# A change to a kernel

A Trainium2 kernel in raw Bass. Each change is traced through the code before it is run; then its result is given, and at the end why.

## The inputs

From the reference program:

~~~python
D_MODEL = 1024
BATCH = 1
SEQ = 512
DEPTH = 1
HEAD_DIM = 64
N_HEADS_SB = 8
N_HEADS_DIL = 8
D_SB = N_HEADS_SB * HEAD_DIM
D_DIL = N_HEADS_DIL * HEAD_DIM
D_MIX = D_SB + D_DIL
D_FF = 2816
DIL_CONFIGS = ((128, 1), (512, 4), (2048, 16))
BLOCK = 128
N_BUCKETS = 32
MAX_DISTANCE = 2048
N_MOD = 9
EPS = 1e-6
NEG_INF = -1e30
kernel_name = 'hybrid_stickbreak_dilated_macaron_adaln'
_drawn_inputs = setup_inputs
def setup_inputs(seed: int = 0) -> dict:
    key = jax.random.key(seed)
    ks = jax.random.split(key, 20)
    f32 = jnp.float32
    def nrm(k, shape, scale):
        return jax.random.normal(k, shape, f32) * scale
    def gain(k, shape):
        return 1.0 + 0.05 * jax.random.normal(k, shape, f32)
    L, D = DEPTH, D_MODEL
    return {
        'x': nrm(ks[0], (BATCH, SEQ, D), 1.0),
        'c': nrm(ks[1], (BATCH, D), 1.0),
        'w_ada': nrm(ks[2], (L, D, N_MOD * D), 0.5 * D ** -0.5),
        'b_ada': nrm(ks[3], (L, N_MOD * D), 0.02),
        'g_ffn1': gain(ks[4], (L, D)),
        'w1_gate': nrm(ks[5], (L, D, D_FF), D ** -0.5),
        'w1_up': nrm(ks[6], (L, D, D_FF), D ** -0.5),
        'w1_down': nrm(ks[7], (L, D_FF, D), D_FF ** -0.5),
        'g_mix': gain(ks[8], (L, D)),
        'w_in': nrm(ks[9], (L, D, 3 * D_MIX), D ** -0.5),
        'g_sb_out': gain(ks[10], (L, N_HEADS_SB, HEAD_DIM)),
        'g_dil_out': gain(ks[11], (L, N_HEADS_DIL, HEAD_DIM)),
        'w_out': nrm(ks[12], (L, D_MIX, D), D_MIX ** -0.5),
        'rel_bias': nrm(ks[13], (N_BUCKETS, N_HEADS_DIL), 0.5),
        'g_ffn2': gain(ks[14], (L, D)),
        'w2_gate': nrm(ks[15], (L, D, D_FF), D ** -0.5),
        'w2_up': nrm(ks[16], (L, D, D_FF), D ** -0.5),
        'w2_down': nrm(ks[17], (L, D_FF, D), D_FF ** -0.5),
        'g_final': gain(ks[18], (D,)),
    }
def setup_inputs(seed=0):
    import zlib
    import numpy as np
    out = dict(_drawn_inputs(seed))
    spreads = {}
    factors = {'g_ffn1': 7.683, 'g_mix': 3.881, 'g_sb_out': 26.643, 'g_dil_out': 26.973, 'g_ffn2': 7.951}
    for name, (base, spread) in spreads.items():
        noise = np.random.default_rng([zlib.crc32(name.encode()), seed]).standard_normal(out[name].shape)
        drawn = base * np.exp(spread * noise) if base else spread * noise
        out[name] = jnp.asarray(drawn.astype(out[name].dtype))
    for name, factor in factors.items():
        out[name] = (out[name] * factor).astype(out[name].dtype)
    return out
~~~

## The kernel

This version passes the check below. Parts that the changes do not touch are left out, as marked.

~~~python
import numpy as np
import concourse.bass as bass
from concourse import mybir
from contextlib import ExitStack
SEQ, D, D_FF, DH = 512, 1024, 2816, 64
P = 128
KC = D // P
FC = D_FF // P
NB = SEQ // P
PAIRS = 8
N_SB = 4
D_GRP = 512
EPS = 1e-6
NEG = -1e30
PACK = sum(SEQ - P * j for j in range(NB))
# ... lines 16 to 20 left out
def build(nc, x, c, w_ada, b_ada, g_ffn1, w1_gate, w1_up, w1_down, g_mix, w_in, g_sb_out, g_dil_out, w_out,
# ... lines 22 to 27 left out
    with ctx:
        def sb(name, shape, dt=f32):
            return ctx.enter_context(nc.sbuf_tensor(name, shape, dt))
        def sem(name):
            return ctx.enter_context(nc.semaphore(name))
        xT = sb("xT", [P, KC * SEQ])
        hh = sb("hh", [P, KC, SEQ], f32r)
        hl = sb("hl", [P, KC, SEQ], f32r)
# ... lines 36 to 43 left out
        ones = sb("ones", [P, P])
# ... lines 45 to 49 left out
        eps = sb("eps", [P, 2])
# ... lines 51 to 56 left out
        def place(name, shape, dt=f32):
            size = 4 * int(np.prod(shape[1:]))
            assert at[0] + size <= 4 * ARENA
            at[0] += size
            return nc.alloc_sbuf_tensor_at(name, shape, dt, offset=arena_at + at[0] - size)
# ... lines 62 to 69 left out
        guh = place("guh", [P, FC * SEQ], f32r)
        gul = place("gul", [P, FC * SEQ], f32r)
        at[0] = 0
        oTh = place("oTh", [P, PAIRS * SEQ], f32r)
        oTl = place("oTl", [P, PAIRS * SEQ], f32r)
        qh, ql = place("qh", [P, SEQ], f32r), place("ql", [P, SEQ], f32r)
        kh, kl = place("kh", [P, SEQ], f32r), place("kl", [P, SEQ], f32r)
        vsb = place("vsb", [P, SEQ])
# ... lines 78 to 85 stand in the diff
        at[0] = 0
        o_nat = place("o_nat", [P, NB, D])
        sil = [tmp[:, 0, :], tmp[:, 1, :]]
        gut = [tmp[:, 2, :], tmp[:, 3, :]]
        ssum = tmp[:, 4, :]
        adaf = ada[:, :, :].rearrange("p t n -> p (t n)")
        tbl = [adaf[:, SEQ * n:SEQ * n + SEQ] for n in range(2)]
        ident_r, ntri, nones, negm = (maskr[:, n, :] for n in range(4))
        ps = ctx.enter_context(nc.psum_tensor("ps", [P, 8, SEQ], f32))
        def bank(n):
            return ps[:, n, :]
# ... lines 97 to 102 stand in the diff
        OFF = [0, 512, 896, 1152]
        PB = [(0, 0), (1, 0), (2, 0), (2, 256)]
        WID = [SEQ - P * j for j in range(NB)]
        by_token = bank(B_P).rearrange("p (b e n) -> p b e n", b=NB, e=2)
# ... lines 107 to 115 left out
        slots = {}
        for name, o, n in (("A", 0, SLOT), ("B", SLOT, SLOT), ("q", 0, 1024), ("k", 1024, 1024), ("v", 2048, 1024)):
            slots[name] = dict(raw=w_raw[:, o:o + n], hi=w_hi[:, o:o + n], lo=w_lo[:, o:o + n],
                               loaded=sem(f"s_loaded_{name}"), his=sem(f"s_hi_{name}"),
                               split=sem(f"s_split_{name}"))
        s_sq, s_ssum, s_stat, s_ln, s_rstd = (sem(n) for n in ("s_sq", "s_ssum", "s_stat", "s_ln", "s_rstd"))
        s_t, s_h, s_hh, s_hl = (sem(n) for n in ("s_t", "s_h", "s_hh", "s_hl"))
        s_gate, s_sil, s_up, s_gu, s_guh, s_gul = (sem(n) for n in ("s_gate", "s_sil", "s_up", "s_gu", "s_guh", "s_gul"))
        s_half, s_y, s_xn = sem("s_half"), sem("s_y"), sem("s_xn")
        s_pq, s_qh, s_qr, s_pk, s_kh, s_kr = (sem(n) for n in ("s_pq", "s_qh", "s_qr", "s_pk", "s_kh", "s_kr"))
        s_pv, s_vsb, s_vt, s_vh, s_vr, s_vz = (sem(n) for n in ("s_pv", "s_vsb", "s_vt", "s_vh", "s_vr", "s_vz"))
        s_s, s_abs, s_e, s_l, s_sp, s_sph, s_spl = (sem(n) for n in ("s_s", "s_abs", "s_e", "s_l", "s_sp", "s_sph", "s_spl"))
        s_tr, s_w, s_wh, s_wlo = (sem(n) for n in ("s_tr", "s_w", "s_wh", "s_wlo"))
        s_avh = sem("s_avh")
        s_tbl = [sem("s_tbl0"), sem("s_tbl1")]
        s_zt, s_nm, s_ex, s_rd, s_pn = (sem(n) for n in ("s_zt", "s_nm", "s_ex", "s_rd", "s_pn"))
        s_osq, s_ost, s_oln, s_ors, s_ot, s_oh, s_ol = (
            sem(n) for n in ("s_osq", "s_ost", "s_oln", "s_ors", "s_ot", "s_oh", "s_ol"))
        s_copies, s_ident = sem("s_copies"), sem("s_ident")
        s_fy, s_ft, s_fo, s_out = sem("s_fy"), sem("s_ft"), sem("s_fo"), sem("s_out")
        N_FFN1, N_DOWN1, N_OUT, N_FFN2, N_DOWN2 = 0, 11, 19, 21, 32
# ... lines 137 to 140 left out
        Y_OUT, Y_FFN2 = KC, 2 * KC
        def X(ch):
            return xT[:, SEQ * ch:SEQ * ch + SEQ]
        def part(t, n):
            return t[:, OFF[n]:OFF[n] + WID[n]]
        block = ctx.enter_context(nc.Block())
        @block.sync
        def _(sp):
# ... lines 149 to 231 left out
        def _(pool):
            pool.sem_inc(s_adah, 1)
            pool.sem_inc(s_adap, 1)
            nc.gpsimd.memset(rel[:], 1.0).then_inc(s_rel1, 1)
            nc.gpsimd.memset(ones[:], 1.0).then_inc(s_ones, 1)
            nc.gpsimd.memset(eps[:, 0:1], EPS).then_inc(s_eps, 1)
            nc.gpsimd.memset(eps[:, 1:2], 1.0).then_inc(s_eps, 1)
            tt = nc.gpsimd.tensor_tensor
# ... lines 240 to 242 left out
            for n, b in enumerate(ADA_POOL):
# ... lines 244 to 247 left out
                tt(a[:, 0:4, :], a[:, 0:4, :], a[:, 4:8, :], ALU.add).then_inc(s_adax, 1)
                pool.wait_ge(s_adax, 2 * n + 2)
                tt(a[:, 0:2, :], a[:, 0:2, :], a[:, 2:4, :], ALU.add).then_inc(s_sump, 1)
            with pool.Fori(0, ADA_LOOP // 2) as i:
                for r in range(2):
                    n = 2 * i + r
                    acc = ada_acc[:, r, :]
                    for e in range(2):
# ... lines 256 to 259 left out
                        tt(a[:, 0:2, :], a[:, 0:2, :], a[:, 2:4, :], ALU.add).then_inc(s_adac, 1)
                        pool.wait_ge(s_adac, 5 * n + 2 * e + 2)
                        if e == 0:
                            pool.wait_ge(s_adam, n + 1)
                            tt(acc, a[:, 0, :], a[:, 1, :], ALU.add).then_inc(s_adah, 1)
                    tt(a[:, 0, :], a[:, 0, :], a[:, 1, :], ALU.add).then_inc(s_adac, 1)
# ... lines 266 to 282 stand in the diff
            def hi(name, n):
                s = slots[name]
                act.wait_ge(s["loaded"], 16 * n + 16)
                fn(s["hi"], s["raw"], ACT.Copy).then_inc(s["his"], 1)
# ... lines 287 to 297 left out
            act.sem_inc(s_sil, 2)
            act.sem_inc(s_oln, 1)
            act.wait_ge(s_masks, 16)
            fn(ident[:], maskf[:], ACT.Copy).then_inc(s_ident, 1)
            act.wait_ge(s_eps, 2)
            act.wait_ge(s_vecs, 1)
            fn(csil[:], vecs[:, 72:80], ACT.Silu).then_inc(s_csil, 1)
# ... lines 305 to 311 left out
            for ch in range(KC):
                act.wait_ge(s_xt, ch + 1)
                fn(X(ch), bank(ch % 2), ACT.Copy).then_inc(s_xev, 1)
            act.wait_ge(s_brow, 1)
            fn(brow[0:8, 0:512], ps[0:8, 2, :], ACT.Copy).then_inc(s_browc, 1)
            fn(brow[0:8, 512:640], ps[0:8, 3, 0:128], ACT.Copy).then_inc(s_browc, 1)
# ... lines 318 to 343 left out
            def square(k, ch, buf):
                act.wait_ge(s_xn, KC * (k - 1) + ch + 3)
                act.wait_ge(s_ssum, 9 * (k - 1) + ch)
                fn(gut[buf], xT[:, ds(ch * SEQ, SEQ)], ACT.Square).then_inc(s_sq, 1)
            def ffn(f, n0, n1):
# ... lines 349 to 351 left out
                with act.Fori(0, GB) as i:
                    j0 = 2 * i + FC * f
                    for r in range(2):
                        act.wait_ge(s_gate, j0 + r + 1)
                        act.wait_ge(s_gu, j0 + r + 1)
                        fn(sil[r], bank(r), ACT.Silu).then_inc(s_sil, 1)
                    hi("A", n0 + i + 1)
                    for r in range(2):
                        act.wait_ge(s_gu, j0 + r + 3)
                        fn(guh[:, ds(i * 1024 + SEQ * r, SEQ)], gut[r], ACT.Copy).then_inc(s_guh, 1)
                    hi("B", n0 + i + 1)
                def down(m, r, last):
# ... lines 364 to 367 left out
                    if not last:
                        hi("B", n1 + m + 1)
                with act.Fori(0, 3) as i:
# ... lines 371 to 373 left out
                down(7, 1, True)
            hi("A", N_FFN1)
            ffn(0, N_FFN1, N_DOWN1)
            def evac_q(p):
                act.wait_ge(s_pq, p + 1)
                fn(qh[:], bank(B_P), ACT.Copy, scale=DH ** -0.5).then_inc(s_qh, 1)
            def evac_k(p, b=B_P):
                act.wait_ge(s_pk, p + 1)
                fn(kh[:], bank(b), ACT.Copy).then_inc(s_kh, 1)
# ... lines 383 to 388 stand in the diff
                act.wait_ge(s_abs, h + 1)
# ... lines 390 to 403 stand in the diff
                    last = fn(part(E[r], n), part(E[r], n), ACT.Exp, bias=stats[:, r, 1, n:n + 1],
# ... lines 405 to 443 stand in the diff
                hi(name, 0)
            act.wait_ge(s_stat, 1)
            act.dma_start(maskm[:], masks.rearrange("m p n -> p m n")).then_inc(s_masks, 16)
            modulated(1)
            act.wait_ge(s_masks, 32)
# ... lines 449 to 473 stand in the diff
                act.wait_ge(s_ft, ch + 1)
                fn(o_nat[:, :, P * ch:P * ch + P], bank(ch % 2).rearrange("p (b n) -> p b n", b=NB),
                   ACT.Copy).then_inc(s_fo, 1)
        @block.vector
        def _(dve):
            tt, stt = nc.vector.tensor_tensor, nc.vector.scalar_tensor_tensor
            def lo(name, n):
                s = slots[name]
                dve.wait_ge(s["his"], n + 1)
                tt(s["lo"], s["raw"], s["hi"].bitcast(f32), ALU.subtract).then_inc(s["split"], 1)
            for s in slots.values():
                dve.sem_inc(s["split"], 1)
            dve.sem_inc(s_xn, 2)
            dve.sem_inc(s_gu, 2)
            dve.sem_inc(s_wlo, 2)
            dve.sem_inc(s_ot, 1)
            dve.sem_inc(s_modv, 1)
            dve.wait_ge(s_vect, 1)
            nc.vector.tensor_copy(vecs[:], ps[:, 4, 0:120]).then_inc(s_vecs, 1)
            for b in range(NB):
# ... lines 494 to 496 left out
                nc.vector.tensor_scalar(diag[:, b % 2, :], ident[:], sumsq[:, b:b + 1], None, ALU.mult).then_inc(s_diag, 1)
            def add_squares(k, ch, buf):
                dve.wait_ge(s_sq, KC * (k - 1) + ch + 1)
                dve.wait_ge(s_ssum, 9 * (k - 1) + ch + 1)
                tt(ssum, ssum, gut[buf], ALU.add).then_inc(s_ssum, 1)
            def ada_first(n):
                dve.wait_ge(s_adav, n + 1)
                a = ada0[ADA_DVE[n]][:, :, :, :].rearrange("p t m n -> p t (m n)")
                tt(a[:, 0:4, :], a[:, 0:4, :], a[:, 4:8, :], ALU.add).then_inc(s_sumv, 1)
                dve.wait_ge(s_sumv, 2 * n + 1)
                tt(a[:, 0:2, :], a[:, 0:2, :], a[:, 2:4, :], ALU.add).then_inc(s_sumv, 1)
            def mod_first(ch):
                dve.wait_ge(s_mod0, ch + 1)
                tt(mod[:, ch:ch + KC + 1:KC], ps[:, B_MOD0[ch % 3], 0:2], vecs[:, ch:ch + KC + 1:KC], ALU.add).then_inc(s_modv0, 1)
                dve.wait_ge(s_modv0, ch + 1)
                stt(amp[:, ch:ch + 1], mod[:, KC + ch:KC + ch + 1], 1.0, vecs[:, 80 + ch:81 + ch], ALU.add, ALU.mult).then_inc(s_amp0, 1)
                dve.wait_ge(s_amp0, ch + 1)
            def ada_vec(n, col):
                dve.wait_ge(s_adam, n + 3)
                o = 2 * ADA_FIRST + 2 * n
                tt(mod[:, ds(o, 2)], ps[:, B_MOD, col:col + 2], vecs[:, ds(o, 2)], ALU.add).then_inc(s_modv, 1)
            def amplitude(k, count):
                stt(amp[:, KC * k:KC * k + KC], mod[:, 24 * k + 8:24 * k + 16], 1.0, vecs[:, 80 + 8 * k:88 + 8 * k],
                    ALU.add, ALU.mult).then_inc(s_amp, 1)
                dve.wait_ge(s_amp, count)
            def gate_of(k, factor, count):
                nc.vector.tensor_scalar(hgate[:, KC * k:KC * k + KC], mod[:, 24 * k + 16:24 * k + 24], factor, None,
                                        ALU.mult).then_inc(s_amp, 1)
                dve.wait_ge(s_amp, count)
            def modulated(k):
                dve.wait_ge(s_rstd, k + 1)
                def h_lo(ch):
                    dve.wait_ge(s_hh, KC * k + ch + 1)
                    tt(hl[:, ch, :], sil[ch % 2], hh[:, ch, :].bitcast(f32), ALU.subtract).then_inc(s_hl, 1)
                for ch in range(KC):
# ... lines 532 to 534 left out
                    tt(gut[ch % 2], X(ch), ssum, ALU.mult).then_inc(s_t, 1)
                    dve.wait_ge(s_t, KC * k + ch + 1)
                    nc.vector.tensor_scalar(sil[ch % 2], gut[ch % 2], amp[:, KC * k + ch:KC * k + ch + 1],
                                            mod[:, 24 * k + ch:24 * k + ch + 1], ALU.mult, ALU.add).then_inc(s_h, 1)
# ... lines 539 to 541 left out
                        h_lo(ch)
                    elif ch >= 1:
                        h_lo(ch - 1)
# ... lines 545 to 555 stand in the diff
                dve.wait_ge(s_browd, 16)
                with dve.Fori(0, GB) as i:
                    j0 = 2 * i + FC * f
                    lo("A", n0 + i + 1)
                    if f == 0:
                        ada_vec(2 * i, 0)
                    for r in range(2):
                        dve.wait_ge(s_sil, j0 + r + 3)
                        dve.wait_ge(s_up, j0 + r + 1)
                        tt(gut[r], sil[r], bank(2 + r), ALU.mult).then_inc(s_gu, 1)
                        dve.wait_ge(s_guh, j0 + r + 1)
                        o = i * 1024 + SEQ * r
                        tt(gul[:, ds(o, SEQ)], gut[r], guh[:, ds(o, SEQ)].bitcast(f32), ALU.subtract).then_inc(s_gul, 1)
                    lo("B", n0 + i + 1)
                    if f == 0:
                        ada_vec(2 * i + 1, 2)
                if f == 0:
                    dve.wait_ge(s_modv, 2 * GB + 1)
                    gate_of(0, 0.5, 1)
# ... lines 575 to 581 stand in the diff
                    for r in range(2):
                        down(2 * i + r, r, False)
                        if f == 0:
                            ada_vec(2 * i + r + 2 * GB, 4 * r)
                down(6, 0, False)
                down(7, 1, True)
            lo("A", N_FFN1)
            ffn(0, N_FFN1, N_DOWN1)
            def q_lo(p):
                dve.wait_ge(s_qh, p + 1)
                stt(ql[:], bank(B_P), DH ** -0.5, qh[:].bitcast(f32), ALU.mult, ALU.subtract).then_inc(s_qr, 1)
            def k_lo(p, b=B_P):
                dve.wait_ge(s_kh, p + 1)
                tt(kl[:], bank(b), kh[:].bitcast(f32), ALU.subtract).then_inc(s_kr, 1)
            def v_lo(p):
                dve.wait_ge(s_vh, p + 1)
                tt(vpl[:, :, 0:3:2, :], by_token, vph[:, :, 0:3:2, :].bitcast(f32), ALU.subtract).then_inc(s_vr, 1)
            def stick_abs(h, r):
                dve.wait_ge(s_s, h + 1)
                for e, z in two(E[r], B_Z[r]):
                    last = nc.vector.tensor_scalar(e.bitcast(i32), z.bitcast(i32), 0x7FFFFFFF, None, ALU.bitwise_and)
                last.then_inc(s_abs, 1)
            def stick_softplus(h, r):
                dve.wait_ge(s_l, h + 1)
# ... lines 606 to 614 stand in the diff
                nc.vector.memset(carrier[:], 0.0)
                for n in range(NB):
                    b, o = PB[n]
                    last = nc.vector.tensor_tensor_reduce(
                        out=part(E[r], n), in0=ps[:, B_Z[r] + b, o:o + WID[n]], in1=tbl[r][:, P * n:SEQ],
                        scale=1.0, scalar=-3.0e38, op0=ALU.add, op1=ALU.max, accum_out=stats[:, r, 0, n:n + 1])
                last.then_inc(s_zt, 1)
                dve.wait_ge(s_zt, h - H0 + 1)
                nc.vector.tensor_scalar(stats[:, r, 1, :], stats[:, r, 0, :], -1.0, None, ALU.mult).then_inc(s_nm, 1)
            def dil_normal(h, r):
                dve.wait_ge(s_ex, h - H0 + 1)
                nc.vector.reciprocal(stats[:, r, 3, :], stats[:, r, 2, :]).then_inc(s_rd, 1)
                dve.wait_ge(s_rd, h - H0 + 1)
                for n in range(NB):
                    last = nc.vector.tensor_scalar(part(E[r], n), part(E[r], n), stats[:, r, 3, n:n + 1], None, ALU.mult)
# ... lines 630 to 671 stand in the diff
            amplitude(2, 4)
            gate_of(2, 0.5, 5)
            modulated(1)
# ... lines 675 to 697 stand in the diff
                if ch >= 2:
                    dve.wait_ge(s_ft, ch - 1)
                stt(sil[ch % 2], X(ch), vecs[:, 104 + ch:105 + ch], ssum, ALU.mult, ALU.mult).then_inc(s_fy, 1)
        @block.tensor
        def _(pe):
            mm = nc.tensor.matmul
            def product(dst, w_h, w_l, a_h, a_l, start, stop):
                mm(dst, w_h, a_h, start=start, stop=False, skip_group_check=True)
                mm(dst, w_h, a_l, start=False, stop=False, skip_group_check=True)
                return mm(dst, w_l, a_h, start=False, stop=stop, skip_group_check=True)
            def tile(name, t, cols, col):
# ... lines 709 to 716 stand in the diff
            nc.tensor.transpose(ps[:, 4, 0:120], rows[0:120, :], ident[0:120, 0:120]).then_inc(s_vect, 1)
            pe.wait_ge(s_ones, 1)
            for b in range(NB):
                pe.wait_ge(s_diag, b + 1)
                mm(ps[:, B_ST, P * b:P * b + P], ones[:], diag[:, b % 2, :], start=True, stop=True).then_inc(s_bcast, 1)
# ... lines 722 to 730 left out
            mm(ps[0:8, 3, 0:128], rel[0:33, 0:8], oneh[0:33, 512:640], start=True, stop=True).then_inc(s_brow, 1)
            def stat(k):
                pe.wait_ge(s_ssum, 9 * k)
                mm(bank(B_ST), ones[:], ssum, start=True, stop=True).then_inc(s_stat, 1)
# ... lines 735 to 746 left out
            def ada_block(n, r, col):
                pe.wait_ge(s_adap, n + 2)
                pe.wait_ge(s_modv, n + 1)
                for e in range(2):
                    last = mm(ps[:, B_MOD, col + e:col + e + 1], ada_acc[:, r, P * e:P * e + P], ones[:, 0:1],
# ... lines 752 to 757 stand in the diff
                for k in range(KC):
                    if f == 0 and k == 0:
                        pe.wait_ge(s_browc, 2)
                        modulation_first(0)
                        modulation_first(1)
# ... lines 763 to 774 stand in the diff
                    ada_block(1, 1, 2)
                with pe.Fori(1, GB) as i:
                    j0 = 2 * i + FC * f
                    for name, free, done, b0 in (("A", s_sil, s_gate, 0), ("B", s_gu, s_up, 2)):
                        pe.wait_ge(slots[name]["split"], n0 + i + 2)
                        for r in range(2):
                            pe.wait_ge(free, j0 + r + 1)
                            for k in range(KC):
                                w_h, w_l = tile(name, k, 256, P * r)
                                last = product(bank(b0 + r), w_h, w_l, hh[:, k, :], hl[:, k, :], k == 0, k == KC - 1)
                            last.then_inc(done, 1)
# ... lines 786 to 788 left out
                def down(m, r):
                    pe.wait_ge(s_xn, m + Y_FFN2 * f + 1)
                    for n, name in enumerate("AB"):
                        pe.wait_ge(slots[name]["split"], n1 + m + 2)
                        pe.wait_ge(s_gul, FC * f + 11 * n + 11)
                        for k in range(11):
                            w_h, w_l = tile(name, k, P, 0)
# ... lines 796 to 800 left out
                    last.then_inc(s_y, 1)
                with pe.Fori(0, ADA_DOWN // 2) as i:
# ... lines 803 to 805 left out
                            ada_block(2 * i + r + 2 * GB, r, 4 * r)
                down(6, 0)
# ... lines 808 to 819 stand in the diff
                for b in range(NB):
                    last = nc.tensor.transpose(ps[:, B_P, P * b:P * b + P], vsb[:, P * b:P * b + P], ident[:])
                last.then_inc(s_vt, 1)
            def stick_scores(h, r):
                f = slice(DH * r, DH * r + DH)
                for j in range(NB):
                    b, o = PB[j]
                    dst = ps[:, B_Z[r] + b, o:o + WID[j]]
                    keys, queries = slice(P * j, P * j + P), slice(P * j, SEQ)
                    product(dst, kh[f, keys], kl[f, keys], qh[f, queries], ql[f, queries], j < 3, False)
                    last = mm(ps[:, B_Z[r] + b, o:o + P], ident_r, negm, start=False, stop=True, skip_group_check=True)
                last.then_inc(s_s, 1)
            def stick_suffix(h, r):
                pe.wait_ge(s_spl, h + 1)
                for j in range(NB):
# ... lines 835 to 841 stand in the diff
            def dil_scores(h, r):
                f = slice(DH * r, DH * r + DH)
                for n in range(NB):
                    b, o = PB[n]
                    i = NB - 1 - n
                    qs, keys = slice(P * i, P * i + P), slice(0, WID[n])
                    last = product(ps[:, B_Z[r] + b, o:o + WID[n]], qh[f, qs], ql[f, qs], kh[f, keys], kl[f, keys],
                                   n < 3, True)
                last.then_inc(s_s, 1)
            def dil_transpose(h, r):
                pe.wait_ge(s_pn, h - H0 + 1)
                for i in range(NB):
                    for j in range(i + 1):
                        b, o = PB[j]
                        src = E[r][:, OFF[NB - 1 - i] + P * j:OFF[NB - 1 - i] + P * j + P]
                        o += P * (i - j)
                        last = nc.tensor.transpose(ps[:, B_Z[r] + b, o:o + P], src, ident[:])
                last.then_inc(s_tr, 1)
            def attend(h, r):
# ... lines 861 to 893 stand in the diff
                pe.wait_ge(s_hl, KC + k + 1)
                for name, b, done in (("q", B_P, s_pq), ("k", B_O, s_pk), ("v", B_Z[0], s_pv)):
                    w_h, w_l = tile(name, k, P, 0)
                    last = product(bank(b), w_h, w_l, hh[:, k, :], hl[:, k, :], k == 0, k == KC - 1)
                    if k == KC - 1:
                        last.then_inc(done, 1)
# ... lines 900 to 922 stand in the diff
                pe.wait_ge(s_fy, ch + 1)
                if ch >= 2:
                    pe.wait_ge(s_fo, ch - 1)
                for b in range(NB):
                    last = nc.tensor.transpose(ps[:, ch % 2, P * b:P * b + P], sil[ch % 2][:, P * b:P * b + P], ident[:])
# ... lines 928 to 967 left out
~~~

## The check

Each version is built for the chip and then run in the instruction-level simulator with its race detector on. The run must end, and the outputs must be finite and agree with the reference within bounds. A version can fail by a data race, a semaphore race, a deadlock, NaN or inf, wrong values, a read of memory that it has not written, or a refusal by the build. The simulator fills memory that was never written with NaN and refuses most reads of bytes that still belong to an earlier tile.

## Change 1, to the kernel above

~~~diff
--- before.py
+++ after.py
@@ -78,8 +78,8 @@
         vph = place("vph", [P, NB, 3, DH], f32r)
         vpl = place("vpl", [P, NB, 3, DH], f32r)
         E = [place("E0", [P, PACK]), place("E1", [P, PACK])]
-        sph, spl = place("sph", [P, PACK], f32r), place("spl", [P, PACK], f32r)
-        wth, wtl = place("wth", [P, PACK], f32r), place("wtl", [P, PACK], f32r)
+        mh = [place("mh0", [P, PACK], f32r), place("mh1", [P, PACK], f32r)]
+        ml = [place("ml0", [P, PACK], f32r), place("ml1", [P, PACK], f32r)]
         maskm = place("maskm", [P, 5, P])
         maskr = place("maskr", [P, 4, P], f32r)
         halves = maskm[:, 4, :]
@@ -97,6 +97,7 @@
         B_Y, B_MOD, B_ST = (4, 5), 6, 7
         B_MOD0 = (4, 5, 6)
         B_Z, B_O, B_P = (0, 3), 6, 7
+        B_OUT = (7, 0, 1, 2, 4, 5, 3, 6)
         def two(ap, b0):
             return [(ap[:, 0:512], bank(b0)),
                     (ap[:, 512:1280].rearrange("p (b n) -> p b n", b=2), ps[:, b0 + 1:b0 + 3, 0:384])]
@@ -266,17 +267,18 @@
                     pool.wait_ge(s_adac, 5 * n + 5)
                     pool.wait_ge(s_adah, n + 2)
                     tt(acc, acc, a[:, 0, :], ALU.add).then_inc(s_adap, 1)
-            pool.wait_ge(s_hl, 2 * KC)
+            def lo(name, p):
+                s = slots[name]
+                pool.wait_ge(s["his"], p + 1)
+                tt(s["lo"], s["raw"], s["hi"].bitcast(f32), ALU.subtract).then_inc(s["split"], 1)
+            for name in "qkv":
+                lo(name, 0)
+            pool.wait_ge(s_stat, 1)
             nc.gpsimd.memset(vph[:].bitcast(f32), 0.0).then_inc(s_vz, 1)
             nc.gpsimd.memset(vpl[:].bitcast(f32), 0.0).then_inc(s_vz, 1)
-            with pool.Fori(0, N_SB) as p:
-                for r in range(2):
-                    h = 2 * p + r
-                    pool.wait_ge(s_sp, h + 1)
-                    pool.wait_ge(s_tr, h + 1)
-                    nc.gpsimd.tensor_tensor(sph[:], E[r][:], ones[:, 0:1].broadcast_to([P, PACK]), ALU.mult).then_inc(s_sph, 1)
-                    pool.wait_ge(s_sph, h + 1)
-                    nc.gpsimd.tensor_tensor(spl[:], E[r][:], sph[:].bitcast(f32), ALU.subtract).then_inc(s_spl, 1)
+            with pool.Fori(1, PAIRS) as p:
+                for name in "qkv":
+                    lo(name, p)
         @block.scalar
         def _(act):
             fn = nc.scalar.activation
@@ -383,6 +385,7 @@
             def evac_v(p, b=B_P):
                 act.wait_ge(s_pv, p + 1)
                 fn(vsb[:], bank(b), ACT.Copy).then_inc(s_vsb, 1)
+            def evac_values(p):
                 act.wait_ge(s_vt, p + 1)
                 fn(vph[:, :, 0:3:2, :], by_token, ACT.Copy).then_inc(s_vh, 1)
             def stick_softplus(h, r):
@@ -390,14 +393,16 @@
                 fn(E[r][:], E[r][:], ACT.Exp, scale=-1.0).then_inc(s_e, 1)
                 act.wait_ge(s_e, h + 1)
                 fn(E[r][:], E[r][:], ACT.Ln, bias=eps[:, 1:2]).then_inc(s_l, 1)
+            def softplus_hi(h, r):
+                act.wait_ge(s_sp, h + 1)
+                fn(mh[r][:], E[r][:], ACT.Copy).then_inc(s_sph, 1)
             def stick_weights(h, r):
-                act.wait_ge(s_tr, h + 2)
+                act.wait_ge(s_tr, h + 1)
                 for o, z in two(E[r], B_Z[r]):
                     last = fn(o, z, ACT.Exp)
                 last.then_inc(s_w, 1)
                 act.wait_ge(s_w, h + 1)
-                act.wait_ge(s_avh, h + 1)
-                fn(wth[:], E[r][:], ACT.Copy).then_inc(s_wh, 1)
+                fn(mh[r][:], E[r][:], ACT.Copy).then_inc(s_wh, 1)
             def dil_exp(h, r):
                 act.wait_ge(s_nm, h - H0 + 1)
                 for n in range(NB):
@@ -405,39 +410,55 @@
                               accum_out=stats[:, r, 2, n:n + 1])
                 last.then_inc(s_ex, 1)
             def dil_weights(h, r):
-                act.wait_ge(s_tr, h + 2)
-                act.wait_ge(s_avh, h + 1)
-                for o, z in two(wth, B_Z[r]):
+                act.wait_ge(s_tr, h + 1)
+                for o, z in two(mh[r], B_Z[r]):
                     last = fn(o, z, ACT.Copy)
                 last.then_inc(s_wh, 1)
-            def head_out(p):
-                act.wait_ge(s_avh, 2 * p + 3)
+            def out_square(p):
+                act.wait_ge(s_avh, 2 * p + 2)
                 fn(gut[0], bank(B_O), ACT.Square).then_inc(s_osq, 1)
+            def out_rstd(p, b=B_P):
                 act.wait_ge(s_ost, p + 1)
-                fn(sil[1], bank(B_P), ACT.Ln, bias=eps[:, 0:1], scale=1.0 / DH).then_inc(s_oln, 1)
+                fn(sil[1], bank(b), ACT.Ln, bias=eps[:, 0:1], scale=1.0 / DH).then_inc(s_oln, 1)
                 act.wait_ge(s_oln, p + 2)
                 fn(sil[1], sil[1], ACT.Exp, scale=-0.5).then_inc(s_ors, 1)
+            def out_hi(p):
                 act.wait_ge(s_ot, p + 2)
                 fn(oTh[:, ds(p * SEQ, SEQ)], sil[0], ACT.Copy).then_inc(s_oh, 1)
-            def mix_pair(p, dil, proj):
+            def mix_pair(p, dil, first=False, proj=True, more=True):
                 h = 2 * p
-                first, second = (dil_exp, dil_weights) if dil else (stick_softplus, stick_weights)
-                if proj:
-                    hi("q", p + 1)
-                first(h, 0)
-                if proj:
-                    hi("k", p + 1)
-                first(h + 1, 1)
+                begin, weights = (dil_exp, dil_weights) if dil else (stick_softplus, stick_weights)
+                if not first:
+                    out_rstd(p - 1)
+                begin(h, 0)
+                if not first:
+                    out_hi(p - 1)
+                begin(h + 1, 1)
+                if not dil:
+                    softplus_hi(h, 0)
                 if proj:
                     evac_q(p + 1)
-                    hi("v", p + 1)
-                second(h, 0)
+                if not dil:
+                    softplus_hi(h + 1, 1)
+                if more:
+                    hi("q", p + 2)
                 if proj:
                     evac_k(p + 1)
-                second(h + 1, 1)
+                    if more:
+                        hi("k", p + 2)
+                    else:
+                        hi("A", N_OUT)
+                weights(h, 0)
+                weights(h + 1, 1)
                 if proj:
                     evac_v(p + 1)
-                head_out(p)
+                    if more:
+                        hi("v", p + 2)
+                    else:
+                        hi("B", N_OUT)
+                out_square(p)
+                if proj:
+                    evac_values(p + 1)
             nc.scalar.preload_act_table_set("natural_log_exp_and_others")
             for name in "qkv":
                 act.wait_ge(s_half, KC)
@@ -449,25 +470,25 @@
             fn(maskr[:], maskm[:, 0:4, :], ACT.Copy).then_inc(s_maskr, 1)
             evac_q(0)
             evac_k(0, B_O)
+            evac_v(0, B_Z[0])
             act.wait_ge(s_vz, 2)
-            evac_v(0, B_Z[0])
-            with act.Fori(0, N_SB) as p:
-                mix_pair(p, False, True)
-            with act.Fori(N_SB, PAIRS - 1) as p:
-                mix_pair(p, True, True)
-            mix_pair(PAIRS - 1, True, False)
-            hi("A", N_OUT)
-            hi("B", N_OUT)
-            with act.Fori(0, 1) as i:
-                for r in range(4):
-                    square(2, 4 * i + r, r % 2)
-                    if r == 1:
-                        hi("A", N_OUT + i + 1)
-                hi("B", N_OUT + i + 1)
-            for r in range(4):
-                square(2, 4 + r, r % 2)
-                if r == 1:
-                    hi("A", N_OUT + 2)
+            evac_values(0)
+            for name in "qkv":
+                hi(name, 1)
+            mix_pair(0, False, first=True)
+            with act.Fori(1, N_SB) as p:
+                mix_pair(p, False)
+            with act.Fori(N_SB, PAIRS - 2) as p:
+                mix_pair(p, True)
+            mix_pair(PAIRS - 2, True, more=False)
+            mix_pair(PAIRS - 1, True, proj=False, more=False)
+            out_rstd(PAIRS - 1, B_OUT[5])
+            out_hi(PAIRS - 1)
+            for ch in range(KC):
+                if ch in (1, 3, 5):
+                    act.wait_ge(s_y, Y_OUT + ch + 1)
+                    hi("ABA"[ch // 2], (N_OUT + 1, N_OUT + 1, N_FFN2)[ch // 2])
+                square(2, ch, ch % 2)
             ffn(1, N_FFN2, N_DOWN2)
             rstd(3)
             for ch in range(KC):
@@ -545,11 +566,11 @@
                 if k > 0:
                     h_lo(KC - 1)
                 nc.vector.memset(ssum, 0.0).then_inc(s_ssum, 1)
-            def residual(y, ch, b, k, g):
+            def residual(y, ch, b, buf, k, g):
                 dve.wait_ge(s_y, y + 1)
                 xs = xT[:, ds(ch * SEQ, SEQ)]
                 stt(xs, bank(b), hgate[:, ds(ch + KC * g, 1)], xs, ALU.mult, ALU.add).then_inc(s_xn, 1)
-                add_squares(k, ch, b % 2)
+                add_squares(k, ch, buf)
             def ffn(f, n0, n1):
                 lo("B", n0)
                 modulated(2 * f)
@@ -575,7 +596,7 @@
                 def down(m, r, last):
                     if not last:
                         lo("A", n1 + m + 1)
-                    residual(Y_FFN2 * f + m, m, B_Y[r], 2 * f + 1, 2 * f)
+                    residual(Y_FFN2 * f + m, m, B_Y[r], r, 2 * f + 1, 2 * f)
                     if not last:
                         lo("B", n1 + m + 1)
                 with dve.Fori(0, 3) as i:
@@ -606,9 +627,12 @@
                 for e, z in two(E[r], B_Z[r]):
                     last = stt(e, z, 0.0, e, ALU.max, ALU.add)
                 last.then_inc(s_sp, 1)
+            def softplus_lo(h, r):
+                dve.wait_ge(s_sph, h + 1)
+                tt(ml[r][:], E[r][:], mh[r][:].bitcast(f32), ALU.subtract).then_inc(s_spl, 1)
             def stick_lo(h, r):
                 dve.wait_ge(s_wh, h + 1)
-                tt(wtl[:], E[r][:], wth[:].bitcast(f32), ALU.subtract).then_inc(s_wlo, 1)
+                tt(ml[r][:], E[r][:], mh[r][:].bitcast(f32), ALU.subtract).then_inc(s_wlo, 1)
             def dil_scores(h, r):
                 dve.wait_ge(s_s, h + 1)
                 dve.wait_ge(s_tbl[r], 8 * (h - r) - 16 * N_SB + 16)
@@ -630,42 +654,42 @@
                 last.then_inc(s_pn, 1)
             def dil_lo(h, r):
                 dve.wait_ge(s_wh, h + 1)
-                for (l, z), (w, _) in zip(two(wtl, B_Z[r]), two(wth, B_Z[r])):
+                for (l, z), (w, _) in zip(two(ml[r], B_Z[r]), two(mh[r], B_Z[r])):
                     last = tt(l, z, w.bitcast(f32), ALU.subtract)
                 last.then_inc(s_wlo, 1)
-            def head_out(p):
+            def out_norm(p):
                 dve.wait_ge(s_ors, p + 1)
                 stt(sil[0], bank(B_O), vecs[:, ds(p + 112, 1)], sil[1], ALU.mult, ALU.mult).then_inc(s_ot, 1)
+            def out_lo(p):
                 dve.wait_ge(s_oh, p + 1)
                 o = ds(p * SEQ, SEQ)
                 tt(oTl[:, o], sil[0], oTh[:, o].bitcast(f32), ALU.subtract).then_inc(s_ol, 1)
-            def mix_pair(p, dil, proj):
+            def mix_pair(p, dil, first=False, proj=True, more=True):
                 h = 2 * p
-                if proj:
-                    lo("q", p + 1)
-                (dil_scores if dil else stick_abs)(h, 0)
-                if proj:
-                    lo("k", p + 1)
-                if dil:
-                    dil_scores(h + 1, 1)
-                    dil_normal(h, 0)
-                    dil_normal(h + 1, 1)
-                else:
-                    stick_softplus(h, 0)
-                    stick_abs(h + 1, 1)
-                    stick_softplus(h + 1, 1)
+                scores = dil_scores if dil else stick_abs
+                scores(h, 0)
+                if not first:
+                    out_norm(p - 1)
+                scores(h + 1, 1)
+                if not first:
+                    out_lo(p - 1)
+                for r in range(2):
+                    if dil:
+                        dil_normal(h + r, r)
+                    else:
+                        stick_softplus(h + r, r)
+                        softplus_lo(h + r, r)
                 if proj:
                     q_lo(p + 1)
-                    lo("v", p + 1)
-                (dil_lo if dil else stick_lo)(h, 0)
-                if proj:
                     k_lo(p + 1)
-                (dil_lo if dil else stick_lo)(h + 1, 1)
+                    if not more:
+                        lo("A", N_OUT)
+                else:
+                    lo("B", N_OUT)
+                for r in range(2):
+                    (dil_lo if dil else stick_lo)(h + r, r)
                 if proj:
                     v_lo(p + 1)
-                head_out(p)
-            for name in "qkv":
-                lo(name, 0)
             dve.wait_ge(s_modv, ADA_LOOP + 1)
             amplitude(1, 2)
             gate_of(1, 1.0, 3)
@@ -675,23 +699,19 @@
             q_lo(0)
             k_lo(0, B_O)
             v_lo(0)
-            with dve.Fori(0, N_SB) as p:
-                mix_pair(p, False, True)
-            with dve.Fori(N_SB, PAIRS - 1) as p:
-                mix_pair(p, True, True)
-            mix_pair(PAIRS - 1, True, False)
-            lo("A", N_OUT)
-            lo("B", N_OUT)
-            with dve.Fori(0, 1) as i:
-                for r in range(4):
-                    residual(4 * i + r + Y_OUT, 4 * i + r, B_Y[r % 2], 2, 1)
-                    if r == 1:
-                        lo("A", N_OUT + i + 1)
-                lo("B", N_OUT + i + 1)
-            for r in range(4):
-                residual(Y_OUT + 4 + r, 4 + r, B_Y[r % 2], 2, 1)
-                if r == 1:
-                    lo("A", N_OUT + 2)
+            mix_pair(0, False, first=True)
+            with dve.Fori(1, N_SB) as p:
+                mix_pair(p, False)
+            with dve.Fori(N_SB, PAIRS - 2) as p:
+                mix_pair(p, True)
+            mix_pair(PAIRS - 2, True, more=False)
+            mix_pair(PAIRS - 1, True, proj=False, more=False)
+            out_norm(PAIRS - 1)
+            out_lo(PAIRS - 1)
+            for ch in range(KC):
+                residual(Y_OUT + ch, ch, B_OUT[ch], ch % 2, 2, 1)
+                if ch in (0, 2, 4):
+                    lo("ABA"[ch // 2], (N_OUT + 1, N_OUT + 1, N_FFN2)[ch // 2])
             ffn(1, N_FFN2, N_DOWN2)
             dve.wait_ge(s_rstd, 4)
             for ch in range(KC):
@@ -709,8 +729,6 @@
                 s = slots[name]
                 o = t * cols + col
                 return s["hi"][:, o:o + P], s["lo"][:, o:o + P]
-            pe.sem_inc(s_avh, 1)
-            pe.sem_inc(s_tr, 1)
             pe.sem_inc(s_adam, 2)
             pe.wait_ge(s_vec, 128)
             pe.wait_ge(s_ident, 1)
@@ -752,6 +770,12 @@
                               start=True, stop=True)
                 last.then_inc(s_adam, 1)
             def ffn(f, n0, n1):
+                early = range(4 - f)
+                def first_product(b, k):
+                    w_h, w_l = tile("AB"[b // 2], k, 256, P * (b % 2))
+                    last = product(bank(b), w_h, w_l, hh[:, k, :], hl[:, k, :], k == 0, k == KC - 1)
+                    if k == KC - 1:
+                        last.then_inc(s_gate if b < 2 else s_up, 1)
                 for name, free in (("A", s_sil), ("B", s_gu)):
                     pe.wait_ge(slots[name]["split"], n0 + 2)
                     pe.wait_ge(free, FC * f + 2)
@@ -763,12 +787,11 @@
                     if f == 0 and 1 <= k < KC - 1:
                         modulation_first(k + 1)
                     pe.wait_ge(s_hl, 16 * f + k + 1)
-                    for n, name in enumerate("AB"):
-                        for r in range(2):
-                            w_h, w_l = tile(name, k, 256, P * r)
-                            last = product(bank(2 * n + r), w_h, w_l, hh[:, k, :], hl[:, k, :], k == 0, k == KC - 1)
-                            if k == KC - 1:
-                                last.then_inc(s_gate if n == 0 else s_up, 1)
+                    for b in early:
+                        first_product(b, k)
+                for b in range(len(early), 4):
+                    for k in range(KC):
+                        first_product(b, k)
                 if f == 0:
                     pe.wait_ge(s_modv0, KC)
                     ada_block(0, 0, 0)
@@ -808,12 +831,12 @@
                 down(7, 1)
                 stat(2 * f + 1)
             ffn(0, N_FFN1, N_DOWN1)
-            def project(name, p, free, count, done):
+            def project(name, p, b, free, count, done):
                 pe.wait_ge(slots[name]["split"], p + 2)
                 pe.wait_ge(free, count)
                 for k in range(KC):
                     w_h, w_l = tile(name, k, P, 0)
-                    last = product(bank(B_P), w_h, w_l, hh[:, k, :], hl[:, k, :], k == 0, k == KC - 1)
+                    last = product(bank(b), w_h, w_l, hh[:, k, :], hl[:, k, :], k == 0, k == KC - 1)
                 last.then_inc(done, 1)
             def values_by_token(p):
                 pe.wait_ge(s_vsb, p + 1)
@@ -835,7 +858,7 @@
                     b, o = PB[j]
                     for jj in range(j, NB):
                         dst = ps[:, B_Z[r] + b, o + P * (jj - j):o + WID[j]]
-                        for t in (sph, spl):
+                        for t in (mh[r], ml[r]):
                             last = mm(dst, ntri if jj == j else nones, part(t, jj), start=False, stop=True,
                                       skip_group_check=True)
                 last.then_inc(s_tr, 1)
@@ -861,33 +884,34 @@
                 pe.wait_ge(s_wlo, h + 3)
                 for j in range(NB):
                     v_h, v_l = (v[:, j].rearrange("p e n -> p (e n)")[:, DH * r:DH * r + P] for v in (vph, vpl))
-                    last = product(ps[:, B_O, P * j:SEQ], v_h, v_l, part(wth, j), part(wtl, j), r == 0 and j == 0,
+                    last = product(ps[:, B_O, P * j:SEQ], v_h, v_l, part(mh[r], j), part(ml[r], j), r == 0 and j == 0,
                                    j == NB - 1)
                 last.then_inc(s_avh, 1)
-            def mix_pair(p, dil, proj):
+            def scores(p, r, dil):
+                pe.wait_ge(s_qr, p + 1)
+                pe.wait_ge(s_kr, p + 1)
+                pe.wait_ge(s_wlo, 2 * p + r + 1)
+                (dil_scores if dil else stick_scores)(2 * p + r, r)
+            def out_stat(p, b=B_P):
+                pe.wait_ge(s_osq, p + 1)
+                mm(bank(b), halves, gut[0], start=True, stop=True).then_inc(s_ost, 1)
+            def mix_pair(p, dil, first=False):
                 h = 2 * p
-                for r in range(2):
-                    pe.wait_ge(s_qr, p + 1)
-                    pe.wait_ge(s_kr, p + 1)
-                    pe.wait_ge(s_wlo, h + r + 1)
-                    (dil_scores if dil else stick_scores)(h + r, r)
-                if proj:
-                    project("q", p + 1, s_oln, p + 1, s_pq)
-                (dil_transpose if dil else stick_suffix)(h, 0)
-                if proj:
-                    project("k", p + 1, s_qr, p + 2, s_pk)
+                transform = dil_transpose if dil else stick_suffix
+                scores(p, 0, dil)
                 pe.wait_ge(s_vr, p + 1)
-                pe.wait_ge(s_ot, p + 1)
+                if not first:
+                    out_stat(p - 1)
+                scores(p, 1, dil)
+                project("q", p + 1, B_P, s_oln, p + 1, s_pq)
+                project("k", p + 1, B_O, s_ot, p + 1, s_pk)
+                transform(h, 0)
+                transform(h + 1, 1)
+                project("v", p + 1, B_P, s_qr, p + 2, s_pv)
+                pe.wait_ge(s_kr, p + 2)
                 attend(h, 0)
-                (dil_transpose if dil else stick_suffix)(h + 1, 1)
-                if proj:
-                    project("v", p + 1, s_kr, p + 2, s_pv)
                 attend(h + 1, 1)
-                if proj:
-                    values_by_token(p + 1)
-                    pe.wait_ge(s_vr, p + 2)
-                pe.wait_ge(s_osq, p + 1)
-                mm(bank(B_P), halves, gut[0], start=True, stop=True).then_inc(s_ost, 1)
+                values_by_token(p + 1)
             for name in "qkv":
                 pe.wait_ge(slots[name]["split"], 2)
             for k in range(KC):
@@ -900,23 +924,44 @@
             pe.wait_ge(s_kr, 1)
             pe.wait_ge(s_maskr, 1)
             values_by_token(0)
-            with pe.Fori(0, N_SB) as p:
-                mix_pair(p, False, True)
-            with pe.Fori(N_SB, PAIRS - 1) as p:
-                mix_pair(p, True, True)
-            mix_pair(PAIRS - 1, True, False)
-            pe.wait_ge(s_ol, PAIRS)
-            with pe.Fori(0, 2) as i:
-                for r in range(4):
-                    name = "AABB"[r]
-                    pe.wait_ge(slots[name]["split"], N_OUT + i + 2)
-                    pe.wait_ge(s_xn, 4 * i + r + Y_OUT + 1)
-                    for k in range(KC):
-                        w_h, w_l = tile(name, k, 256, P * (r % 2))
-                        o = SEQ * k
-                        last = product(bank(B_Y[r % 2]), w_h, w_l, oTh[:, o:o + SEQ], oTl[:, o:o + SEQ], k == 0,
-                                       k == KC - 1)
+            mix_pair(0, False, first=True)
+            with pe.Fori(1, N_SB) as p:
+                mix_pair(p, False)
+            with pe.Fori(N_SB, PAIRS - 2) as p:
+                mix_pair(p, True)
+            mix_pair(PAIRS - 2, True)
+            def out_part(ch, pairs):
+                name = "AABB"[ch % 4]
+                pe.wait_ge(slots[name]["split"], N_OUT + ch // 4 + 2)
+                for k in pairs:
+                    pe.wait_ge(s_ol, k + 1)
+                    w_h, w_l = tile(name, k, 256, P * (ch % 2))
+                    o = SEQ * k
+                    last = product(bank(B_OUT[ch]), w_h, w_l, oTh[:, o:o + SEQ], oTl[:, o:o + SEQ], k == 0, k == PAIRS - 1)
+                if k == PAIRS - 1:
                     last.then_inc(s_y, 1)
+            p, h = PAIRS - 1, 2 * PAIRS - 2
+            scores(p, 0, True)
+            pe.wait_ge(s_vr, p + 1)
+            out_stat(p - 1)
+            scores(p, 1, True)
+            pe.wait_ge(s_oln, p + 1)
+            out_part(0, range(0, 4))
+            dil_transpose(h, 0)
+            out_part(0, range(4, 6))
+            dil_transpose(h + 1, 1)
+            out_part(0, range(6, 7))
+            pe.wait_ge(s_ot, p + 1)
+            attend(h, 0)
+            out_part(1, range(0, 7))
+            attend(h + 1, 1)
+            out_part(2, range(0, 4))
+            out_stat(p, B_OUT[5])
+            out_part(2, range(4, 7))
+            for ch in range(3):
+                out_part(ch, range(7, 8))
+            for ch in range(3, KC):
+                out_part(ch, range(8))
             stat(2)
             ffn(1, N_FFN2, N_DOWN2)
             for ch in range(KC):
~~~

### Trace

1. The hunks, in order.
- Arena: `sph, spl, wth, wtl` become `mh[0..1]`, `ml[0..1]`, four [P, PACK] f32r tensors as before.
- Banks: new `B_OUT = (7, 0, 1, 2, 4, 5, 3, 6)`.
- Pool: the softplus split goes; `lo` for slots q, k, v comes in; the memsets of `vph`/`vpl` wait `s_stat` 1.
- ACT: `evac_values` split from `evac_v`; `softplus_hi`; `s_tr` and `s_avh` counts lose one; `head_out` becomes `out_square`, `out_rstd`, `out_hi`; new `mix_pair`; new output-projection tail.
- DVE: `softplus_lo`, `out_norm`, `out_lo`, new `mix_pair`, `residual` with a `buf` argument, new tail.
- PE: initial `s_avh`, `s_tr` increments removed; `ffn` with `early`; `project` takes a bank; new `mix_pair`; unrolled last pair with `out_part`.

2. Space. Four tensors of PACK = 1280 fp32 columns are replaced by four of the same size. The arena total is unchanged.

3. `s_tr` and `s_avh`. PE drops both initial increments. For head h, `act.wait_ge(s_tr, h + 1)` is met by the transform of head h, the (h+1)-th increment. `out_square(p)` waits `s_avh` 2p+2: both attends of pair p. The constants agree with the removal.

4. Does `mh[r]` get overwritten while PE reads it? `stick_weights(h, r)` writes `mh[r]` after `s_tr` h+1, so the suffix matmuls reading it have finished. `softplus_hi(h, r)` for pair p follows `out_square(p-1)` on ACT, which waited `s_avh` 2p, so both attends of pair p-1 are done. `ml[r]` is written by DVE after `s_sph` or `s_wh`, which carry the same order. This closes.

5. Slots q, k, v. `split` starts at 1 and `lo(name, p)` brings it to p+2. `project(name, p+1, ...)` waits p+3, met by Pool's `lo(name, p+1)`. That follows `hi(name, p+1)`, issued one pair earlier on ACT (for p=0, in the loop before `mix_pair(0)`). `hi("q", p+2)` comes after `evac_q(p+1)`, which waits `s_pq`, so PE has left the slot. The Pool subtraction has SBUF operands only, which is legal for GpSimd. The loading waits on the sync engine are left out; nothing is concluded from them.

6. Pool memsets. `s_stat` 1 comes from the statistics matmul after the down projection. ACT uses the same wait before loading `maskm` into the arena, and matmuls complete in program order according to the Trainium skill's tensor page. The down matmuls that read `guh`/`gul` are therefore finished.

7. Score banks. `scores(p, r)` waits `s_wlo` 2p+r+1, with 2 at the start. At p=1, r=0 it needs 3, so head 0's `lo` is done, and with it the readers of banks 0 to 2. At p=0 the projected v sits in bank 0; `values_by_token(0)` waits `s_vsb`, so it has been read. Closed.

8. Bank 7 at the head of a pair. `out_stat(p-1)` follows `pe.wait_ge(s_vr, p + 1)`, so the transposed values have been read. `project("q", p + 1, B_P, s_oln, p + 1, s_pq)` waits for `s_oln` p+1, which is 1 initial plus p increments: the Ln of `out_rstd(p-1)` has read bank 7. At p=0 the initial 1 meets it. Closed.

9. Bank 6. `project("k", p + 1, B_O, s_ot, p + 1, s_pk)` waits for `out_norm(p-1)`, the last reader of bank 6. So k of pair p+1 goes to bank 6. Which bank do its readers take? On ACT, `mix_pair` calls `evac_k(p + 1)`; the definition is `def evac_k(p, b=B_P)` with `fn(kh[:], bank(b), ACT.Copy)`. On DVE, `k_lo(p + 1)` uses `def k_lo(p, b=B_P)`. No hunk alters either default, and B_P is 7. Only the first calls, `evac_k(0, B_O)` and `k_lo(0, B_O)`, name bank 6. From pair 0's call onward, k is read from bank 7.

10. What bank 7 holds at that time, by hand for p=0. PE: project q(1) into 7, project k(1) into 6, suffix(0), suffix(1), then `project("v", p + 1, B_P, s_qr, p + 2, s_pv)`, whose waits are v's `split` ≥ 3 and `s_qr` ≥ 2. ACT: `evac_q(1)`, softplus_hi(1), hi q(2), then `evac_k(1)` waiting only `s_pk` ≥ 2. DVE: `q_lo(1)` raises `s_qr` to 2, then `k_lo(1)` waits `s_kh` ≥ 2 and reads bank 7.

11. Is v's write to bank 7 ordered after those two reads by another route? Suffix(1) waits `s_spl` 2, which DVE raises before `q_lo(1)`. Slot v's split 3 comes from Pool after `hi("v", 1)`, issued before the pair. `s_qr` 2 is raised by `q_lo(1)`, which needs `evac_q(1)`; on DVE `k_lo(1)` comes after it. None of these depends on `evac_k(1)` or `k_lo(1)`. The wait that would, `pe.wait_ge(s_kr, p + 2)`, stands after project v, just before `attend`; it suits a k in bank 6, not in bank 7. In the other direction `s_pk` says nothing of v. So PE writes bank 7 while ACT and DVE may read it, unordered. The PSUM page warns that such a same-bank, same-quadrant meeting is a `PSUM_COLLISION`.

12. If the accesses happened not to meet in time, `kh` would be a copy of unscaled q and `kl` the matching residue. Every pair from 1 to 7 would score q against q, giving plainly wrong values. So the version cannot pass either way.

13. Does anything stop the run earlier? `evac_q(1)` needs project q(1), which needs split 3 and `s_oln` 1: both reached. Suffix(0) needs `s_spl` 1, from `softplus_lo(0)` after `softplus_hi(0)`, which ACT issues before `evac_q(1)`. No cycle up to project v. `ffn(0)` has `early = range(4)`, the old schedule; `evac_q(0)`, `evac_k(0, B_O)` and `evac_v(0, B_Z[0])` match the banks of the first projection.

14. The tail. `out_part(0)` writes bank 7 after `s_oln` p+1; parts 1 and 2 write banks 0 and 1 after `attend(h, 0)` has waited `s_wlo` h+3, so head h's readers are done. In `ffn(1)` only bank 3 (ch 6) is left out of `early`. No earlier fault arises here.

15. Weighing. The arena, counter shifts, `mh`/`ml` reuse and slot splits close. The moved k projection leaves its two readers on bank 7, where the v projection writes with no wait on `s_kh` or `s_kr`. It is met in pair 0, and the missing order holds on every schedule. A race detector should report it before any comparison; wrong values stand second, should the detector only see accesses that overlap in time.

Verdict before the run: it fails with a data race (chance of passing: 3 in 100).

### Result

The version failed with a data race.

~~~text
PsumBankConflict: PSUM bank conflict (core 0): Activation READ(ps) and the earlier DVE READ(ps) both use PSUM bank 7, partitions 0-31, and nothing orders them: the earlier instruction is DVE instruction #224 and engine Activation is only synchronized with DVE instructions through #222.
Prior Instruction I-1609 : DVE TensorScalarPtr wait:S[s_qh]>=2 out=[dt.float32r@ql_68_set:[[512, 128], [1, 512]]] in=[dt.float32@ps_set+3584:[[4096, 128], [1, 512]], 0.125, dt.float32@qh_67_set:[[512, 128], [1, 512]]] op0=AluOpType.mult reverse0=False op1=AluOpType.subtract reverse1=False apply_transpose=False is_tensor_scalar_addr=False is_scalar_tensor_tensor=True is_tensor_tensor_scan=False negate_second_output=False  update:S[s_qr]++1
Current Instruction I-793 : ACT Activation wait:S[s_pk]>=2 out=[dt.float32r@kh_69_set:[[512, 128], [1, 512]]] in=[dt.float32@ps_set+3584:[[4096, 128], [1, 512]], 0, 1, 0] func=ActivationFunctionType.Copy  update:S[s_kh]++1
~~~

## Trying a fix

Step 9 found this: the repeated K calls keep the default `b=B_P`. In the message, I-793 (`s_pk` >= 2) is `evac_k(1)` and I-1609 (`s_qh` >= 2) is `q_lo(1)`, both on bank 7. The repair must make both K readers follow the projection to bank 6.

~~~diff
--- before.py
+++ after.py
@@ -380,5 +380,5 @@
                 act.wait_ge(s_pq, p + 1)
                 fn(qh[:], bank(B_P), ACT.Copy, scale=DH ** -0.5).then_inc(s_qh, 1)
-            def evac_k(p, b=B_P):
+            def evac_k(p, b=B_O):
                 act.wait_ge(s_pk, p + 1)
                 fn(kh[:], bank(b), ACT.Copy).then_inc(s_kh, 1)
@@ -612,5 +612,5 @@
                 dve.wait_ge(s_qh, p + 1)
                 stt(ql[:], bank(B_P), DH ** -0.5, qh[:].bitcast(f32), ALU.mult, ALU.subtract).then_inc(s_qr, 1)
-            def k_lo(p, b=B_P):
+            def k_lo(p, b=B_O):
                 dve.wait_ge(s_kh, p + 1)
                 tt(kl[:], bank(b), kh[:].bitcast(f32), ALU.subtract).then_inc(s_kr, 1)
~~~

Both readers now use bank 6, where `project` writes k only after `s_ot` p+1. `k_lo` follows `evac_k` through `s_kh`, and `attend` waits `s_kr` p+2 before overwriting the bank. In bank 7, project v waits `s_qr` p+2, which covers both q readers. No count or space changes. The remaining risk is a later fault, in the last pair, the output projection or the left-out loads, that pair 0 hid; passing is likely. Chance of passing: 85 in 100.

The patched version passed the check.

The pass confirms that both k readers belong on `B_O`, and it shows no further fault behind the first in the last pair or the output projection; the patched version was not run on a chip. The patch cures the fault with no added wait and gives up no part of the change. The explicit `B_O` in `evac_k(0, B_O)` and `k_lo(0, B_O)` is now redundant. The two hunks were not tested apart.

## Why change 1 failed

Two engines may not touch one PSUM bank and quadrant at once, two reads included, as the Trainium skill's PSUM page states; the check reports any such pair that nothing orders. In the earlier kernel `project("k", p + 1, s_qr, p + 2, s_pk)` made `s_pk` imply that `q_lo` had finished. The changed call waits for the slot's `split` and `s_ot`, and neither follows `q_lo(1)`. A chip would be harmed: the reads can collide, and k is taken from the wrong bank in any case.

The trace in hindsight. Step 9 decided it, and it holds. Steps 10 and 11 carried the race to the v projection's write of bank 7 against `evac_k(1)` and `k_lo(1)`, which is also unordered. The run reported an earlier pair of accesses, two reads. Step 10 had the ingredients, "waiting only `s_pk` ≥ 2", but did not set the two reads against each other. The result settles that the race is reported before any comparison; the wrong k values of step 12 were not observed. Step 12 is also too narrow in naming only q: a read that comes after project v has written bank 7 takes v instead, which is wrong as well. The patched version has neither fault. The loading waits that step 5 left open are not printed; the patched version shares them and passes.

To carry over. When a product moves to another PSUM bank, check every helper that reads it, default arguments included, and check which reads of the old bank were ordered only by the wait that the move replaced; two reads by different engines count.
